# A change to a kernel

A Trainium2 kernel in raw Bass. Each change is traced through the code before it is run; then its result is given, and at the end why.

## The inputs

From the reference program:

~~~python
D_MODEL = 1024
BATCH = 1
SEQ = 256
DEPTH = 1
D_RNN = D_MODEL
N_RNN_BLOCKS = 8
RNN_BLOCK = D_RNN // N_RNN_BLOCKS
RNN_CONV_W = 4
LRU_C = 8.0
D_CONF = D_MODEL
CONF_CONV_W = 31
N_GROUPS = 4
EXPERTS_PER_GROUP = 8
N_EXPERTS = N_GROUPS * EXPERTS_PER_GROUP
TOP_K_IN_GROUP = 2
D_EXPERT = 256
RMS_EPS = 1e-6
LN_EPS = 1e-5
SPLITS = (D_RNN, 2 * D_RNN, 2 * D_RNN + D_CONF, 2 * D_RNN + 2 * D_CONF,
          2 * D_RNN + 2 * D_CONF + D_MODEL)
D_IN_PROJ = 2 * D_RNN + 2 * D_CONF + 2 * D_MODEL
kernel_name = "hawk_conformer_hmoe_block"
_drawn_inputs = setup_inputs
def setup_inputs(seed: int = 0) -> dict:
    key = jax.random.key(seed)
    ks = jax.random.split(key, 24)
    f32 = jnp.float32
    L = DEPTH
    def nrm(k, shape, scale):
        return jax.random.normal(k, shape, f32) * scale
    a0 = jax.random.uniform(ks[6], (L, D_RNN), f32, 0.9, 0.999)
    return {
        "x": jax.random.normal(ks[0], (BATCH, SEQ, D_MODEL), f32),
        "g_mix": 1.0 + nrm(ks[1], (L, D_MODEL), 0.01),
        "w_in": nrm(ks[2], (L, D_MODEL, D_IN_PROJ), D_MODEL ** -0.5),
        "rnn_conv_w": nrm(ks[3], (L, RNN_CONV_W, D_RNN), RNN_CONV_W ** -0.5),
        "rnn_conv_b": nrm(ks[4], (L, D_RNN), 0.01),
        "lru_w_r": nrm(ks[5], (L, N_RNN_BLOCKS, RNN_BLOCK, RNN_BLOCK), RNN_BLOCK ** -0.5),
        "lru_b_r": nrm(ks[7], (L, N_RNN_BLOCKS, RNN_BLOCK), 0.01),
        "lru_w_i": nrm(ks[8], (L, N_RNN_BLOCKS, RNN_BLOCK, RNN_BLOCK), RNN_BLOCK ** -0.5),
        "lru_b_i": nrm(ks[9], (L, N_RNN_BLOCKS, RNN_BLOCK), 0.01),
        "lru_a_param": jnp.log(a0) - jnp.log1p(-a0),
        "w_rnn_out": nrm(ks[10], (L, D_RNN, D_MODEL), D_RNN ** -0.5),
        "conf_conv_w": nrm(ks[11], (L, CONF_CONV_W, D_CONF), CONF_CONV_W ** -0.5),
        "conf_conv_b": nrm(ks[12], (L, D_CONF), 0.01),
        "conf_ln_g": 1.0 + nrm(ks[13], (L, D_CONF), 0.01),
        "conf_ln_b": nrm(ks[14], (L, D_CONF), 0.01),
        "w_conf_out": nrm(ks[15], (L, D_CONF, D_MODEL), D_CONF ** -0.5),
        "w_out": nrm(ks[16], (L, D_MODEL, D_MODEL), D_MODEL ** -0.5),
        "g_ffn": 1.0 + nrm(ks[17], (L, D_MODEL), 0.01),
        "w_group_router": nrm(ks[18], (L, D_MODEL, N_GROUPS), D_MODEL ** -0.5),
        "b_group_router": nrm(ks[19], (L, N_GROUPS), 0.01),
        "w_expert_router": nrm(ks[20], (L, D_MODEL, N_EXPERTS), D_MODEL ** -0.5),
        "b_expert_router": nrm(ks[21], (L, N_EXPERTS), 0.01),
        "w_gate": nrm(ks[22], (L, N_EXPERTS, D_MODEL, D_EXPERT), D_MODEL ** -0.5),
        "w_up": nrm(ks[23], (L, N_EXPERTS, D_MODEL, D_EXPERT), D_MODEL ** -0.5),
        "w_down": nrm(jax.random.fold_in(key, 99), (L, N_EXPERTS, D_EXPERT, D_MODEL), D_EXPERT ** -0.5),
        "g_final": 1.0 + nrm(jax.random.fold_in(key, 100), (D_MODEL,), 0.01),
    }
def setup_inputs(seed=0):
    import zlib
    import numpy as np
    out = dict(_drawn_inputs(seed))
    spreads = {}
    factors = {'g_mix': 12.03,
     'rnn_conv_b': 8.801,
     'lru_b_r': 36.98,
     'lru_b_i': 29.551,
     'conf_ln_g': 200.0,
     'conf_ln_b': 200.0,
     'b_group_router': 21.568,
     'b_expert_router': 64.0,
     'g_final': 181.31,
     'conf_conv_b': 8.0,
     'g_ffn': 8.0}
    for name, (base, spread) in spreads.items():
        noise = np.random.default_rng([zlib.crc32(name.encode()), seed]).standard_normal(out[name].shape)
        drawn = base * np.exp(spread * noise) if base else spread * noise
        out[name] = __import__('jax').numpy.asarray(drawn.astype(out[name].dtype))
    for name, factor in factors.items():
        out[name] = (out[name] * factor).astype(out[name].dtype)
    return out
~~~

## The kernel

This version passes the check below. Parts that the changes do not touch are left out, as marked.

~~~python
import itertools
from contextlib import ExitStack
import concourse.bass as bass
from concourse import mybir
F32 = mybir.dt.float32
F32R = mybir.dt.float32r
BF16 = mybir.dt.bfloat16
I32 = mybir.dt.int32
ALU = mybir.AluOpType
ACT = mybir.ActivationFunctionType
ENG = mybir.EngineType
AX = mybir.AxisListType.X
P = 128
T = 256
TC = T // P
D = 1024
KC = D // P
CONVW = 31
# ... lines 19 to 22 left out
NG = 4
NE = 32
PER_GROUP = NE // NG
FE = 256
FC = FE // P
SLOTS = 64
QUAD = 4
PANEL = 2048
# ... lines 31 to 52 stand in the diff
FIXED_UNITS = FIXED // QUAD * QUAD_UNITS
SPAN_UNITS = NE // QUAD // SPANS * QUAD_UNITS
def rows_quad(quad):
# ... lines 56 to 81 stand in the diff
R_GMIX, R_RCB, R_RCW, R_BR, R_BI, R_A, R_CCB, R_LNG, R_LNB, R_GFFN, R_CCW = 0, 1, 2, 6, 7, 8, 9, 10, 11, 12, 13
NROW = R_CCW + CONVW
def bcast(ap, axis, n):
    shape = list(ap.shape)
    shape[axis] = n
    return ap.broadcast_to(shape)
def build(nc, x, g_mix, w_in, rnn_conv_w, rnn_conv_b, lru_w_r, lru_b_r, lru_w_i, lru_b_i, lru_a_param,
          w_rnn_out, conf_conv_w, conf_conv_b, conf_ln_g, conf_ln_b, w_conf_out, w_out, g_ffn,
          w_group_router, b_group_router, w_expert_router, b_expert_router, w_gate, w_up, w_down,
          g_final, out):
    stack = ExitStack()
    mixer_mem = ExitStack()
    def sb(name, shape, dt=F32, where=None):
        return (where or stack).enter_context(nc.sbuf_tensor(name, shape, dt))
# ... lines 96 to 101 left out
    def sem(name):
        return stack.enter_context(nc.semaphore(name))
    with stack:
        ps = stack.enter_context(nc.psum_tensor("ps", [P, 8, 512], F32))
        with ExitStack() as alias:
            ring = sb("ring", [P, 2 * LOW, PANEL], F32, alias)
        ring_r = sb("ring_r", [P, 2 * LOW, PANEL], F32R)
        with ExitStack() as alias:
# ... lines 110 to 134 stand in the diff
        capacity = sb("capacity", [P, MAX_ROUNDS - 1])
        selT = sb("selT", [P, 2, T], F32R)
        wslot = sb("wslot", [P, 2])
        ssp = sb("ssp", [P, TC, SEG])
        u_hi = sb("u_hi", [P, KC, T], F32R, mixer_mem)
        u_lo = sb("u_lo", [P, KC, T], F32R, mixer_mem)
        MIXER = [("bufB", 0), ("bufG", 0), ("cpad", CONVW - 1), ("bufC", 0), ("bufD", 0), ("gateB", 0),
                 ("bufA", RNNW - 1), ("gateA", 0)]
        with ExitStack() as alias:
            bufB, bufG, cpad, bufC, bufD, gateB, bufA, gateA = (
                sb(name, [P, KC, T + pad], F32, alias) for name, pad in MIXER)
        _, bufG_r, cpad_r, bufC_r, _, _, bufA_r, gateA_r = (
            sb(name + "_r", [P, KC, T + pad], F32R, mixer_mem) for name, pad in MIXER)
        vecs = bufB[0:NROW, 0:4, :].rearrange("p a b -> p (a b)")
        gmix = bufD[0:KC, 0, 0:P]
        diag = bufG[:, 0, :]
# ... lines 151 to 173 stand in the diff
        sgate = sb("sgate", [P, FE], F32, moe_mem)
# ... lines 175 to 182 stand in the diff
        router_in = sem("router_in")
        gffn_in = sem("gffn_in")
        gfin_in = sem("gfin_in")
        mixw_full = [sem(f"mixw_full{i}") for i in range(SEG)]
        ex_full = [sem(f"ex_full{i}") for i in range(RING)]
# ... lines 188 to 245 left out
        act_hT = sem("act_hT")
        dve_gw = sem("dve_gw")
        pe_logit = sem("pe_logit")
# ... lines 249 to 256 stand in the diff
        dve_mask = sem("dve_mask")
        dve_rank = sem("dve_rank")
        pe_rankT = sem("pe_rankT")
        dve_comb = sem("dve_comb")
# ... lines 261 to 268 left out
        pe_gather = sem("pe_gather")
        act_xslot = sem("act_xslot")
# ... lines 271 to 308 left out
        group_ps = ps[:, 7, T + TC * (NG + NE):T + TC * (NG + NE) + TC * NG].rearrange("p (t g) -> p t g", t=TC)
# ... lines 310 to 314 left out
            return ps[:, m % LRU_BANKS, 0:T]
        def gate_acc(i, j):
            return ps[:, 4 + i % 2, j * T:(j + 1) * T]
# ... lines 318 to 332 stand in the diff
        def pairs_done(b):
            return block_experts(b)[0] // 2 if b < BLOCKS else PAIRS
        def slot_kn(t, s):
            return t[:, s, :].rearrange("p (k n) -> p k n", k=KC)
        param_rows = [(R_GMIX, g_mix), (R_CCW, conf_conv_w[0]), (R_RCW, rnn_conv_w[0]), (R_RCB, rnn_conv_b),
                      (R_CCB, conf_conv_b), (R_GFFN, g_ffn),
                      (R_BR, lru_b_r.rearrange("l h j -> l (h j)")),
# ... lines 340 to 371 stand in the diff
                else:
                    sp.wait_ge(pe_down, pair + (2 if part == DOWN_ROWS else second + 1))
            def placed(at):
                return nc.values_load(order_e[0:1, bass.ds(at, 1)], engines=[ENG.SP], min_val=0, max_val=NE - 1)
            order = [(seg, p) for p in range(SEG) for seg in (SEG_CVAL, SEG_CGATE)]
            order += [(seg, p) for seg in (SEG_RNN, SEG_GELU, SEG_GA, SEG_GB, 6, 7, 8) for p in range(SEG)]
            for k in range(NMIX):
                if k >= SEG:
                    sp.wait_ge(pe_chunk, KC + 2 * (k - SEG + 1))
                seg, p = order[k]
                if seg < 6:
                    src = win_v[:, :, seg * D + p * PN: seg * D + (p + 1) * PN]
                else:
                    src = tail_v[seg - 6][:, :, p * PN:(p + 1) * PN]
# ... lines 386 to 390 left out
                else:
                    sp.dma_start(slot_kn(ring, MIX_SLOT + k % SEG), src).then_inc(mixw_full[k % SEG], 16)
                if k == HALVED - 1:
                    for r, v in param_parts:
                        sp.dma_start(vecs[r:r + v.shape[0], :], v).then_inc(vec_in, 16)
                if k == 5:
                    for w, v in enumerate((lru_w_r, lru_w_i)):
                        sp.dma_start(lruw[:, w, :, :], v[0].rearrange("h i j -> i h j")).then_inc(lruw_in, 16)
                if k == K_GB:
                    sp.dma_start(wrt[:, :, 0:NG], rows_by_chunk(w_group_router[0])).then_inc(router_in, 16)
# ... lines 401 to 424 stand in the diff
                experts = unit_places(n) if n < FIXED_UNITS else [placed(e) for e in unit_places(n)]
                place_free(0, n)
                load_unit(n, experts=experts)
            sp.wait_ge(rounds_ready, 1)
            n_rounds = nc.values_load(rounds[0:1, 0:1], engines=[ENG.SP], min_val=1, max_val=MAX_ROUNDS)
            with loop(ENG.SP, 1, n_rounds * SPANS) as i:
                for n in range(SPAN_UNITS):
                    experts = [placed(i % SPANS * (NE // SPANS) + e) for e in unit_places(n)]
                    place_free(i, n)
                    load_unit(n, experts=experts)
            sp.wait_ge(pe_gu, n_rounds * PAIRS)
            sp.dma_start(gfin, bcast(g_final.rearrange("(a d) -> a d", a=1), 0, P)).then_inc(gfin_in, 16)
            for tc in range(TC):
                for half in range(2):
                    cols = slice(half * D // 2, (half + 1) * D // 2)
                    if (tc, half) == LAST_OUT:
                        sp.wait_ge(gp_out, 1)
                    else:
                        sp.wait_ge(dve_out, 2 * tc + half + 1)
                    sp.dma_start(out_v[:, tc, cols], hres[:, tc, cols]).then_inc(out_done, 16)
            sp.wait_ge(out_done, 16 * 2 * TC)
        @block.gpsimd
        def _(gp):
            n = [0]
            def link(ins):
                n[0] += 1
                ins.then_inc(gp_step, 1)
                gp.wait_ge(gp_step, n[0])
            link(gp.memset(ident[:, :], 0.0))
            link(gp.memset(ones[:, :], 1.0))
            link(gp.affine_select(out=ident[:, :], in_=ident[:, :], compare_op=ALU.not_equal, fill=1.0, base=0,
                                  pattern=[[-1, P]], channel_multiplier=1))
            gp.memset(stat[:, 21:22], RMS_EPS).then_inc(gp_eps, 1)
            link(gp.memset(ones_b[:, :], 1.0))
            link(gp.affine_select(out=tri_b[:, :], in_=ones_b[:, :], compare_op=ALU.is_gt, fill=0.0, base=0,
                                  pattern=[[1, P]], channel_multiplier=-1))
            link(gp.memset(stat[:, 20:21], LN_EPS))
            link(gp.memset(bufA[:, :, 0:RNNW - 1], 0.0))
            link(gp.memset(cpad[:, :, 0:CONVW - 1], 0.0))
            link(gp.iota(iota_s[:, :], pattern=[[1, SLOTS]], base=1, channel_multiplier=0,
                         allow_small_or_imprecise_dtypes=True))
            link(gp.iota(desc[:, :], pattern=[[-1, NE]], base=NE, channel_multiplier=0,
                         allow_small_or_imprecise_dtypes=True))
            for kind, width in enumerate((SLOTS, SLOTS // 2)):
# ... lines 469 to 480 stand in the diff
                    link(gp.memset(place_slots[:, GROUP_PLACE[u]:GROUP_PLACE[u + 1]], float(SLOTS)))
            rank_first = 0
            for first, last in RANK_PLACES:
                link(gp.iota(place_d[:, first:last], pattern=[[-1, last - first]], base=NE - rank_first,
                             channel_multiplier=0, allow_small_or_imprecise_dtypes=True))
                rank_first += last - first
            link(gp.iota(capacity[:, :], pattern=[[SLOTS // 2, MAX_ROUNDS - 1]], base=SLOTS // 2, channel_multiplier=0,
                         allow_small_or_imprecise_dtypes=True))
            link(gp.iota(place_k[:, 0:1], pattern=[[0, 1]], base=0, channel_multiplier=1,
                         allow_small_or_imprecise_dtypes=True))
            link(gp.memset(place_k[:, 1:2], -1.0))
            link(gp.affine_select(out=place_k[:, 1:2], in_=place_k[:, 1:2], compare_op=ALU.is_ge, fill=0.0,
                                  base=-FIXED, pattern=[[0, 1]], channel_multiplier=1))
            link(gp.iota(place_k[:, 2:3], pattern=[[0, 1]], base=NE, channel_multiplier=-1,
                         allow_small_or_imprecise_dtypes=True))
            gp.affine_select(out=place_k[:, 2:3], in_=place_k[:, 2:3], compare_op=ALU.is_ge, fill=float(NE - FIXED),
                             base=FIXED, pattern=[[0, 1]], channel_multiplier=-1).then_inc(gp_place, 1)
            for k in POOL_LO:
                gp.wait_ge(act_whi, SPLIT.index(k) + 1)
                for part in range(WLO_PARTS):
                    cols = slice(part * PANEL // WLO_PARTS, (part + 1) * PANEL // WLO_PARTS)
# ... lines 502 to 513 stand in the diff
        @block.scalar
        def _(act):
            act.dma_start(gmix, g_mix.rearrange("a (c p) -> (a c) p", p=P)).then_inc(gmix_in, 16)
# ... lines 517 to 526 left out
            act.activation(stat[:, 4:6], stat[:, 0:2], ACT.Sqrt, scale=1.0 / D, bias=stat[:, 21:22]).then_inc(act_std, 1)
            act.wait_ge(dve_gmix, 1)
            for c in range(KC):
                act.wait_ge(pe_uT, c // 2 + 1)
                act.activation(actT[:, c, :], ps[:, 4 + c // 2, c % 2 * T:(c % 2 + 1) * T], ACT.Copy,
                               scale=lsc[:, 6, c:c + 1]).then_inc(act_xg, 1)
            for b in range(4):
                act.wait_ge(dve_uT, b + 1)
                act.activation(uT_pair(u_hi, b), uT_pair(u_full, b), ACT.Copy).then_inc(act_evac, 2)
# ... lines 536 to 544 left out
            def weight_hi(k):
                act.wait_ge(mixw_full[k % SEG], 16 * (k // SEG + 1))
                act.activation(ring_r[:, HI_SLOT + k % SEG, :], ring[:, MIX_SLOT + k % SEG, :], ACT.Copy
                               ).then_inc(act_whi, 1)
            def take_panel(k, func, dst, chunks=(0, 1)):
                for m in [2 * k + j for j in chunks]:
                    c = m % KC
                    act.wait_ge(pe_chunk, KC + m + 1)
                    act.activation(dst[:, c, 0:T], ps[:, m % 4, 0:T], func).then_inc(act_evac, 1)
# ... lines 554 to 666 left out
            act.activation(lnw[:, 2, :], ps[:, 5, 0:T], ACT.Sqrt, scale=1.0 / D, bias=stat[:, 20:21]).then_inc(act_sq, 1)
# ... lines 668 to 670 left out
            for h, half in enumerate(C_HALVES):
                for c in C_CHUNKS[h]:
                    act.activation(bufC[:, c, :], cpad[:, c, CONVW - 1:], ACT.Silu, scale=par[:, c, R_LNG:R_LNG + 1],
                                   bias=par[:, c, R_LNB:R_LNB + 1]).then_inc(act_silu, 1)
                act.wait_ge(act_silu, (h + 1) * KC // 2)
                act.activation(cpad_r[:, half, 0:T], bufC[:, half, :], ACT.Copy).then_inc(act_split, 1)
# ... lines 677 to 679 left out
            for p in range(SEG):
                weight_hi(K_YB + 2 + p)
                for c in (2 * p, 2 * p + 1):
                    act.wait_ge(dve_yb, 2 * c + 2)
                    act.activation(bufA_r[:, c, 0:T], gateA[:, c, :], ACT.Copy).then_inc(act_split, 1)
# ... lines 685 to 694 left out
            def take_hT(p):
                for c in (2 * p, 2 * p + 1):
                    act.wait_ge(pe_hT, c + 1)
                    act.activation(actT[:, c, :], ps[:, c % 2, 0:T], ACT.Copy).then_inc(act_hT, 1)
            ready(ACT.Sqrt, 1)
            for p in range(SEG):
# ... lines 701 to 705 left out
            take_hT(SEG - 1)
            act.wait_ge(dve_rstd2, 1)
            act.wait_ge(dve_hg, 2 * SEG)
# ... lines 709 to 719 stand in the diff
            act.activation(stat[:, 2:4], stat[:, 8:10], ACT.Exp).then_inc(act_rexp, 1)
            def weighted_hi(pair, downs, weights):
                act.wait_ge(pe_down, downs)
                act.wait_ge(dve_ws, weights)
                act.activation(y_hi[:, :], ps[:, 6:8, :].rearrange("p a b -> p (a b)"), ACT.Copy,
                               scale=wslot[:, pair:pair + 1]).then_inc(act_yhi, 1)
            count = count_register(ENG.Activation)
            with loop(ENG.Activation, 0, count) as r:
# ... lines 728 to 744 stand in the diff
                        if pair == 0:
                            weighted_hi(0, r * PAIRS + pairs_done(2 * u + 1), r * NE + 2 * pairs_done(2 * u + 1))
                act.wait_ge(dve_ws, (r + 1) * NE)
                for half in range(2):
                    act.wait_ge((pe_down_half, pe_down)[half], (r + 1) * PAIRS)
                    act.activation(y_hi[:, half * 512:(half + 1) * 512], ps[:, 6 + half, :], ACT.Copy,
                                   scale=wslot[:, 1:2]).then_inc(act_yhi, 1)
# ... lines 752 to 758 stand in the diff
            act.wait_ge(act_fssq, 1)
            act.activation(stat[:, 4:5], stat[:, 0:1], ACT.Sqrt, scale=1.0 / D, bias=stat[:, 21:22]).then_inc(act_fstd, 1)
            act.wait_ge(dve_fin, 1)
            act.activation(stat[:, 5:6], stat[:, 1:2], ACT.Sqrt, bias=stat[:, 21:22]).then_inc(act_fstd, 1)
            act.wait_ge(dve_fin, 3)
            act.activation(last_cols, ps[:, 3, :], ACT.Copy, scale=stat[:, 7:8]).then_inc(act_last, 1)
        @block.vector
        def _(v):
# ... lines 767 to 771 left out
            def link(ins):
                v.wait_ge(dve_step, step(ins))
            def weight_lo(k):
                v.wait_ge(act_whi, SPLIT.index(k) + 1)
                v.tensor_tensor(ring_r[:, MIX_SLOT + k % SEG, :], ring[:, MIX_SLOT + k % SEG, :],
                                ring_r[:, HI_SLOT + k % SEG, :].bitcast(F32), ALU.subtract).then_inc(dve_wlo, 1)
            def operand_lo(count, lo, full, hi):
                v.wait_ge(act_split, count - 1)
                v.tensor_tensor(lo, full, hi.bitcast(F32), ALU.subtract).then_inc(dve_split, 1)
# ... lines 781 to 801 left out
            for half, hi_sem, lo_sem in ((0, act_whi_early, dve_wlo_early), (1, act_whi, dve_wlo)):
                cols = slice(half * PANEL // 2, (half + 1) * PANEL // 2)
                v.wait_ge(hi_sem, 1)
                v.tensor_tensor(ring_r[:, MIX_SLOT + 1, cols], ring[:, MIX_SLOT + 1, cols],
                                ring_r[:, HI_SLOT + 1, cols].bitcast(F32), ALU.subtract).then_inc(lo_sem, 1)
            v.wait_ge(pe_par, 1)
            v.tensor_copy(par[:, :, :].rearrange("p k r -> p (k r)"), par_ps).then_inc(par_ready, 1)
# ... lines 809 to 881 left out
            def sum_chunks(src):
                v.tensor_reduce(lnw[:, 1, :], src.rearrange("p c t -> p t c"), AX, ALU.add).then_inc(dve_chunks, 1)
# ... lines 884 to 889 left out
            for h, half in enumerate(C_HALVES):
                cols = slice(h * D, (h + 1) * D)
# ... lines 892 to 908 left out
            v.tensor_tensor(centred, centred, bcast(lnw[:, 0:1, :], 1, KC), ALU.mult).then_inc(dve_norm, 1)
# ... lines 910 to 914 left out
            for p in range(SEG):
# ... lines 916 to 921 left out
                    operand_lo(6 + c, gateA_r[:, c, :], gateA[:, c, :], bufA_r[:, c, 0:T])
                weight_lo(K_YB + 2 + p)
            def ffn_gain(p):
# ... lines 925 to 931 stand in the diff
                for tc in range(TC):
                    v.wait_ge(pe_wout, 2 * p + tc + 1)
                    hcol = hres[:, tc, p * PN:(p + 1) * PN]
                    v.tensor_tensor(hcol, hcol, ps[:, 4 + tc, 0:PN], ALU.add).then_inc(dve_h, 1)
                if p == 1:
                    v.wait_ge(gffn_in, 16)
                    v.wait_ge(router_in, 64)
                    for c in range(KC):
                        v.tensor_scalar(wrt[:, c, :], wrt[:, c, :], par[:, c, R_GFFN:R_GFFN + 1], None, ALU.mult
# ... lines 941 to 944 left out
            v.wait_ge(act_ssq, TC + 2 * SEG)
            link(v.tensor_reduce(stat[:, 0:2], ssp[:, :, :], AX, ALU.add))
            v.tensor_scalar(stat[:, 2:4], stat[:, 0:2], 1.0 / D, RMS_EPS, ALU.mult, ALU.add).then_inc(dve_var, 1)
# ... lines 948 to 953 left out
            for tc in range(TC):
                last = step(v.scalar_tensor_tensor(out=logit_ps[:, tc, :], in0=ps[:, 2 + tc, 0:NG + NE],
                                                   scalar=stat[:, 6 + tc:7 + tc], in1=brt[:, :],
                                                   op0=ALU.mult, op1=ALU.add))
            v.wait_ge(dve_step, last)
# ... lines 959 to 966 left out
            is_top, q_e, first, rest, rank_in, q_2 = (route_ps[:, a, :, :] for a in (0, 1, 2, 3, 4, 1))
            kept, first_in, second = (rt[:, a, :, :] for a in (4, 11, 8))
# ... lines 969 to 975 left out
            v.tensor_tensor(rt[:, 0, :, 0:NG], gl, bcast(col(12), 2, NG), ALU.subtract).then_inc(dve_route, 1)
# ... lines 977 to 1015 left out
            for tc in range(TC):
                last = step(v.scalar_tensor_tensor(out=rank_in[:, tc, :], in0=ps[:, 6, NE * tc:NE * (tc + 1)],
# ... lines 1018 to 1021 left out
            def fill_sel(u, ranks):
                first, n = group_places(u)
# ... lines 1024 to 1160 left out
        def _(pe):
# ... lines 1162 to 1223 left out
            def split_panel(k, x_hi, x_lo, before, operand=None):
# ... lines 1225 to 1229 left out
                for m in (2 * k, 2 * k + 1):
                    before(m)
                    cols = slice((m % 2) * P, (m % 2 + 1) * P)
# ... lines 1233 to 1283 left out
            def h_transposes(p):
                for c in (2 * p, 2 * p + 1):
                    if c >= 2:
                        pe.wait_ge(act_hT, c - 1)
                    for tc in range(TC):
                        pe.wait_ge(dve_h, 2 * p + tc + 1)
                        last = pe.transpose(ps[:, c % 2, tc * P:(tc + 1) * P], hres[:, tc, c * P:(c + 1) * P],
                                            ident[:, :])
                    last.then_inc(pe_hT, 1)
            def logits(p):
                for c in (2 * p, 2 * p + 1):
                    pe.wait_ge(act_hT, c + 1)
                    for tc in range(TC):
                        last = pe.matmul(ps[:, 2 + tc, 0:NG + NE], actT[:, c, tc * P:(tc + 1) * P], wrt[:, c, :],
# ... lines 1298 to 1318 left out
            logits(SEG - 1).then_inc(pe_logit, 1)
            pe.wait_ge(gp_step, 16)
            pe.wait_ge(gp_place, 1)
            for b in range(4):
# ... lines 1323 to 1326 left out
                last = pe.matmul(ps[:, b, :], ident[:, :], hres[:, b // 2, b % 2 * 512:(b % 2 + 1) * 512],
                                 start=True, stop=False, skip_group_check=True)
            last.then_inc(pe_h_in, 1)
# ... lines 1330 to 1339 left out
            for tc in range(TC):
                last = pe.transpose(ps[0:NE, 7, tc * P:(tc + 1) * P], rt[:, 11, tc, :], ident[:, :])
            last.then_inc(pe_rankT, 1)
            keep_warm(1)
            def place_ranks():
# ... lines 1345 to 1347 left out
                for tc in range(TC):
                    pe.matmul(ranks_ps[:, tc * NE:(tc + 1) * NE], rankT0[:, tc * P:(tc + 1) * P],
                              place[:, 2, :], start=True, stop=True)
                pe.matmul(rankT_ps, place[:, 2, :], rankT0[:, :], start=True, stop=True).then_inc(pe_place, 1)
            def scatter(pair, y, halves=(0, 1), stop=False):
                for nn in halves:
                    for tc in range(TC):
                        last = pe.matmul(ps[:, 2 * tc + nn, :], selT[:, pair, tc * P:(tc + 1) * P],
# ... lines 1356 to 1379 stand in the diff
                    b = 2 * u + pair
                    first, count = block_experts(b)
                    width = P // count
                    if pair == 1:
                        pe.wait_ge(act_hidT, g * 2 + 1)
                    seconds = range(2) if count == QUAD else (pair,)
                    at_end = u == GROUPS - 1 and pair == 1
                    if at_end:
                        pe.wait_ge(dve_selT, g + 1)
# ... lines 1389 to 1410 stand in the diff
                                         start=(tc == 0), stop=(tc == TC - 1))
                    last.then_inc(pe_ws, 1)
                    if pair == 1:
                        pe.wait_ge(dve_selT, g + 1)
                    if b:
                        scatter(1 - pair, y_hi)
                    pe.wait_ge(dve_hid, g * 2 + (pair + 1))
                    for f in range(FC):
                        last = pe.transpose(ps[:, 4, f * P:(f + 1) * P], hid[:, f * P:(f + 1) * P], ident[:, :])
                    last.then_inc(pe_hidT, 1)
                    if b:
                        scatter(1 - pair, y_lo)
# ... lines 1423 to 1444 stand in the diff
                                                 start=(f == 0), stop=(f == FC - 1), skip_group_check=True)
                            if f == FC - 1:
                                last.then_inc((pe_down_half, pe_down)[nn], count // 2)
            count = count_register(ENG.PE)
            with loop(ENG.PE, 0, count) as i:
# ... lines 1450 to 1454 left out
                for half in range(2):
                    pe.wait_ge(act_yhi, i * ROUND_COPIES + (BLOCKS + half))
                    scatter(1, y_hi, halves=(half,))
                for half in range(2):
                    pe.wait_ge(dve_ylo, i * ROUND_COPIES + (BLOCKS + half))
# ... lines 1460 to 1464 left out
def kernel(**inputs):
# ... lines 1466 to 1470 left out
    for name in _INS:
        a = np.ascontiguousarray(inputs[name])
        arrays[f"in_{name}"] = a
        args.append(nc.dram_tensor(f"in_{name}", a.shape, mybir.dt.from_np(a.dtype), kind="ExternalInput").ap())
# ... lines 1475 to 1479 left out
~~~

## The check

Each version is built for the chip and then run in the instruction-level simulator with its race detector on. The run must end, and the outputs must be finite and agree with the reference within bounds. A version can fail by a data race, a semaphore race, a deadlock, NaN or inf, wrong values, a read of memory that it has not written, or a refusal by the build. The simulator fills memory that was never written with NaN and refuses most reads of bytes that still belong to an earlier tile.

## Change 1, to the kernel above

~~~diff
--- before.py
+++ after.py
@@ -31,22 +31,21 @@
 PN = PANEL // KC
 SEG = D // PN
 NMIX = 9 * SEG
-UNITS = 6
-RING = 10
+RING = 22
 PAIRS = NE // 2
-WIDE_GROUP = (False, True, False, True, False)
+WIDE_GROUP = (False, False, True, True, False)
 WIDE_EXPERTS = QUAD * sum(WIDE_GROUP)
 NEXT = 2 * QUAD
 GROUPS = len(WIDE_GROUP)
 BLOCKS = 2 * GROUPS
 GROUP_PLACE = [0, *itertools.accumulate(QUAD if wide else 2 * QUAD for wide in WIDE_GROUP)]
 FIXED = 8
-RANK_PLACES = [(0, 8), (8, 12), (20, 24), (12, 20), (24, 32)]
+RANK_PLACES = [(0, 8), (16, 24), (8, 16), (24, 32)]
 NARROW_FIXED = slice(0, FIXED)
 ROUND_COPIES = BLOCKS + 1
 LAST_OUT = (TC - 1, 1)
 MAX_ROUNDS = T // (SLOTS // 2)
-QUAD_UNITS = 6
+QUAD_UNITS = 12
 ROWS_QUAD = 3
 GATE, UP, DOWN_ROWS, DOWN = range(4)
 SPANS = 2
@@ -56,26 +55,28 @@
     return quad % (SPAN_UNITS // QUAD_UNITS) == ROWS_QUAD
 def quad_part(n):
     quad, m = divmod(n, QUAD_UNITS)
-    return quad, (GATE, UP, DOWN_ROWS if rows_quad(quad) else DOWN)[m // 2], m % 2
+    return quad, (GATE, UP, DOWN_ROWS if rows_quad(quad) else DOWN)[m // 4], m // 2 % 2, m % 2
 def unit_places(n):
-    quad, part, second = quad_part(n)
+    quad, part, second, j = quad_part(n)
     if part == DOWN_ROWS:
-        return [QUAD * quad + j for j in range(QUAD)]
-    return [QUAD * quad + 2 * second + j for j in range(2)]
+        return [QUAD * quad + 2 * j, QUAD * quad + 2 * j + 1]
+    return [QUAD * quad + 2 * second + j]
 def landed(n):
-    return sum(16 * (4 if quad_part(m)[1] == DOWN_ROWS else 2) for m in range(n % RING, n + 1, RING))
+    return sum(16 * len(unit_places(m)) for m in range(n % RING, n + 1, RING))
 def last_in(slot):
     return slot + (SPAN_UNITS - 1 - slot) // RING * RING
 def group_places(u):
     return GROUP_PLACE[u], GROUP_PLACE[u + 1] - GROUP_PLACE[u]
 SECOND = 512.0
 LOW = 6
+HIGH = 18
+GAIN_PLACE, OUT_PLACE = RING - 2, RING - 1
 K_RNN, K_GELU, K_GA, K_GB, K_YA, K_YB, K_WOUT = (n * SEG for n in range(2, 9))
 SPLIT = list(range(1, NMIX))
 POOL_LO = list(range(2, K_YB + 1)) + [K_WOUT + 2, K_WOUT + 3]
 DVE_LO = [k for k in SPLIT if k not in POOL_LO]
 HI_SLOT, MIX_SLOT = SEG, 2 * SEG
-GFIN_SLOT = 4
+GFIN_SLOT = 8
 HALVED = 2
 LRU_BANKS = 6
 WLO_PARTS = 2
@@ -110,25 +111,17 @@
             hres = sb("hres", [P, TC, D], F32, alias)
             actT = sb("actT", [P, KC, T], F32, alias)
         extra = sb("extra", [P, 2, PANEL])
-        with ExitStack() as alias:
-            hidT = sb("hidT", [P, FC, P], F32, alias)
-            place = sb("place", [NE, 3, NE], F32, alias)
-        par = sb("par", [P, KC, NROW])
         ident = sb("ident", [P, P])
         ones = sb("ones", [P, P])
         tri_b = sb("tri_b", [P, P], BF16)
         ones_b = sb("ones_b", [P, P], BF16)
-        with ExitStack() as alias:
-            rankT0 = sb("rankT0", [NE, T], F32, alias)
-            order_e = sb("order_e", [1, NE], I32, alias)
-        wrt = sb("wrt", [P, KC, NG + NE])
-        brt = sb("brt", [P, NG + NE])
+        order_e = sb("order_e", [1, NE], I32)
         stat = sb("stat", [P, 22])
         rounds = sb("rounds", [P, 1], I32)
         iota_s = sb("iota_s", [P, SLOTS])
         desc = sb("desc", [P, NE])
         slot_no = sb("slot_no", [P, 2])
-        block_row = sb("block_row", [NE, BLOCKS, P], BF16)
+        ident_b = sb("ident_b", [NE, NE], BF16)
         place_k = sb("place_k", [NE, 3])
         place_d = sb("place_d", [NE, NE])
         place_slots = sb("place_slots", [P, NE + NEXT])
@@ -151,23 +144,27 @@
         lruw = gateB[:, :, :].rearrange("p (w a) (h j) -> p w (a h) j", w=2, h=2)
         lsc = sb("lsc", [P, 8, KC], F32, mixer_mem)
         lnw = sb("lnw", [P, 3, T], F32, mixer_mem)
+        par = sb("par", [P, KC, NROW], F32, mixer_mem)
+        wrt = sb("wrt", [P, KC, NG + NE], F32, mixer_mem)
+        brt = sb("brt", [P, NG + NE], F32, mixer_mem)
         mixer_mem.close()
         moe_mem = stack
-        ring_high = sb("ring_high", [P, 2 * (RING - 1 - LOW), PANEL], F32, moe_mem)
+        ring_high = sb("ring_high", [P, HIGH - 2 * LOW, PANEL], F32, moe_mem)
         rank = sb("rank", [P, TC, NE + NEXT], F32, moe_mem)
         comb_hl = sb("comb_hl", [P, TC, NE, 2], F32R, moe_mem)
         place_c = sb("place_c", [NE, 3], F32, moe_mem)
         with ExitStack() as alias:
             gffn = sb("gffn", [P, D], F32, alias)
-        hn_hi = sb("hn_hi", [P, TC, D], F32R, moe_mem)
-        with ExitStack() as alias:
-            hg = sb("hg", [P, TC, D], F32, alias)
-        hn_lo = sb("hn_lo", [P, TC, D], F32R, moe_mem)
-        xslot = sb("xslot", [P, KC, QUAD * SLOTS], F32, moe_mem)
+        ring_gain = sb("ring_gain", [P, PANEL], F32, moe_mem)
+        hn = sb("hn", [P, TC, D], F32, moe_mem)
+        ring_out = sb("ring_out", [P, PANEL], F32, moe_mem)
+        xslot = sb("xslot", [P, KC, P], F32, moe_mem)
         with ExitStack() as alias:
             rt = sb("rt", [P, 12, TC, NE], F32, alias)
             logit = sb("logit", [P, TC, NG + NE], F32, alias)
+            place = sb("place", [NE, 3, NE], F32, alias)
             mask = sb("mask", [P, TC, NE], BF16, alias)
+            rankT0 = sb("rankT0", [NE, T], F32, alias)
         y_hi = sb("y_hi", [P, D], F32R, moe_mem)
         y_lo = sb("y_lo", [P, D], F32R, moe_mem)
         sel = sb("sel", [P, TC, QUAD * SLOTS], F32R, moe_mem)
@@ -175,8 +172,9 @@
         with ExitStack() as alias:
             secondT = sb("secondT", [NE, T], F32, alias)
         hid = sb("hid", [P, FE], F32, moe_mem)
+        hidT = sb("hidT", [P, FC, P], F32, moe_mem)
         rankT = sb("rankT", [NE, T], BF16, moe_mem)
-        gfin = ring[:, 2 * GFIN_SLOT, 0:D]
+        gfin = ring[:, GFIN_SLOT, 0:D]
         x_in = [sem(f"x_in{tc}") for tc in range(TC)]
         vec_in = sem("vec_in")
         lruw_in = sem("lruw_in")
@@ -249,8 +247,6 @@
         dve_rstd2 = sem("dve_rstd2")
         dve_hg = sem("dve_hg")
         act_scaled = sem("act_scaled")
-        act_hn = sem("act_hn")
-        gp_hn = sem("gp_hn")
         dve_route = sem("dve_route")
         act_rexp = sem("act_rexp")
         pe_rank = sem("pe_rank")
@@ -318,15 +314,22 @@
         def rnn_acc(i, j):
             return ps[:, 4 + i % 2, j * T:(j + 1) * T]
         u_full = bufC
+        GATHERS = KC // 2 + 2
+        def first_gather(c):
+            return ps[:, 4 + c % 2, 0:2 * P]
         def uT_pair(t, b):
             return t[:, 2 * b:2 * b + 2, :].rearrange("p a b -> p (a b)")
         def by_stride(row):
             return row.rearrange("p (k a) -> p a k", k=KC)
         def unit(n):
             u = n % RING
-            if u == RING - 1:
-                return extra
-            return ring[:, 2 * u:2 * u + 2, :] if u < LOW else ring_high[:, 2 * (u - LOW):2 * (u - LOW) + 2, :]
+            if u == GAIN_PLACE:
+                return ring_gain[:, :]
+            if u == OUT_PLACE:
+                return ring_out[:, :]
+            if u >= HIGH:
+                return extra[:, u - HIGH, :]
+            return ring[:, u, :] if u < 2 * LOW else ring_high[:, u - 2 * LOW, :]
         def block_experts(b):
             first, n = group_places(b // 2)
             return first + b % 2 * n // 2, n // 2
@@ -340,32 +343,31 @@
                       (R_BI, lru_b_i.rearrange("l h j -> l (h j)")), (R_A, lru_a_param),
                       (R_LNG, conf_ln_g), (R_LNB, conf_ln_b)]
         param_parts = [(r + a, v[a:min(a + 16, v.shape[0]), :]) for r, v in param_rows for a in range(0, v.shape[0], 16)]
-        last_cols = xslot[:, 4:6, :].rearrange("p a b -> p (a b)")
+        last_cols = hn[:, 1, 0:512]
         moments = logit[:, 0, 0:12].rearrange("p (h a) -> p h a", h=2)
         block = stack.enter_context(nc.Block())
         @block.sync
         def _(sp):
             for tc in range(TC):
                 sp.dma_start(hres[:, tc, :], x_v[:, tc, :]).then_inc(x_in[tc], 16)
-            def load_unit(n, quarters=range(4), experts=None):
-                _, part, second = quad_part(n)
+            def load_unit(n, experts=None):
+                _, part, second, _ = quad_part(n)
                 experts = experts or unit_places(n)
                 dst, full = unit(n), ex_full[n % RING]
-                for quarter in quarters:
-                    j = quarter // 2
-                    if part == DOWN_ROWS:
-                        src = w_down[0, bass.ds(experts[quarter], 1), :, :].rearrange("a (f p) n -> p (a f) n", p=P)
-                        sp.dma_start(dst[:, j, quarter % 2 * D:(quarter % 2 + 1) * D], src[:, second, :]).then_inc(full, 16)
-                    elif quarter % 2 == 0:
-                        src = {GATE: w_gate, UP: w_up, DOWN: w_down}[part][0, bass.ds(experts[j], 1), :, :]
-                        sp.dma_start(dst[:, j, :], src.rearrange("a (p k) n -> p (a k n)", p=P)).then_inc(full, 16)
+                if part == DOWN_ROWS:
+                    for j in range(2):
+                        src = w_down[0, bass.ds(experts[j], 1), :, :].rearrange("a (f p) n -> p (a f) n", p=P)
+                        sp.dma_start(dst[:, j * D:(j + 1) * D], src[:, second, :]).then_inc(full, 16)
+                else:
+                    src = {GATE: w_gate, UP: w_up, DOWN: w_down}[part][0, bass.ds(experts[0], 1), :, :]
+                    sp.dma_start(dst, src.rearrange("a (p k) n -> p (a k n)", p=P)).then_inc(full, 16)
             def place_free(span, n):
                 if n >= RING:
                     n -= RING
                 else:
                     n = last_in(n)
                     span -= 1
-                quad, part, second = quad_part(n)
+                quad, part, second, _ = quad_part(n)
                 pair = span * (PAIRS // SPANS) + 2 * quad
                 if part < DOWN_ROWS:
                     sp.wait_ge((pe_gu_half, pe_gu)[part], pair + second + 1)
@@ -401,24 +403,29 @@
                     sp.dma_start(wrt[:, :, NG:], rows_by_chunk(w_expert_router[0])).then_inc(router_in, 16)
                     sp.dma_start(brt[:, 0:NG], bcast(b_group_router, 0, P)).then_inc(router_in, 16)
                     sp.dma_start(brt[:, NG:], bcast(b_expert_router, 0, P)).then_inc(router_in, 16)
-                if K_RNN <= k < K_GA:
-                    load_unit((k - K_RNN) // 4, ((k - K_RNN) % 4,))
-                if K_YB - 1 <= k < K_WOUT - 1:
-                    load_unit(LOW, (k - K_YB + 1,))
+                if K_RNN <= k < K_GA and (k - K_RNN) % 2 == 0:
+                    load_unit((k - K_RNN) // 2)
+                if k in (K_YB - 1, K_YB + 1):
+                    load_unit(2 * LOW + (k - K_YB + 1) // 2)
                 if K_WOUT - 1 <= k <= K_WOUT:
                     if k == K_WOUT - 1:
                         sp.wait_ge(dve_chunks, 2)
-                    load_unit(LOW + 1, (2 * (k - K_WOUT + 1),))
+                    load_unit(2 * LOW + 2 + k - K_WOUT + 1)
             sp.wait_ge(pe_chunk, KC + 8 * KC)
             sp.wait_ge(dve_yb, 1)
             sp.dma_start(gffn[:, :], bcast(g_ffn, 0, P)).then_inc(gffn_in, 16)
-            load_unit(LOW + 2)
-            for p in (1, 3):
+            for n in (2 * LOW + 4, 2 * LOW + 5):
+                load_unit(n)
+            for p in range(SEG):
                 sp.wait_ge(pe_wout, 2 * (p + 1))
-                for s in (HI_SLOT + p, MIX_SLOT + p):
-                    load_unit(s // 2)
+                for n in (HI_SLOT + p, MIX_SLOT + p):
+                    load_unit(n)
+            load_unit(OUT_PLACE)
+            sp.wait_ge(dve_hg, 2 * SEG)
+            load_unit(GAIN_PLACE)
             sp.wait_ge(pe_h_in, 1)
-            load_unit(RING - 1)
+            for n in (HIGH, HIGH + 1):
+                load_unit(n)
             for n in range(RING, SPAN_UNITS):
                 if n == FIXED_UNITS:
                     sp.wait_ge(dve_order, 1)
@@ -469,12 +476,9 @@
                 for first in range(0, P, width):
                     link(gp.iota(slot_no[first:first + width, kind:kind + 1], pattern=[[0, 1]], base=1,
                                  channel_multiplier=1, allow_small_or_imprecise_dtypes=True))
-            link(gp.memset(block_row[:, :, :], 0.0))
-            for b in range(BLOCKS):
-                first, count = block_experts(b)
-                rows = block_row[:, b, :].rearrange("q (h s) -> q h s", h=count)
-                link(gp.affine_select(out=rows, in_=rows, compare_op=ALU.not_equal, fill=1.0, base=-first,
-                                      pattern=[[-1, count], [0, P // count]], channel_multiplier=1))
+            link(gp.memset(ident_b[:, :], 0.0))
+            link(gp.affine_select(out=ident_b[:, :], in_=ident_b[:, :], compare_op=ALU.not_equal, fill=1.0, base=0,
+                                  pattern=[[-1, NE]], channel_multiplier=1))
             link(gp.memset(place_slots[:, :], float(SLOTS // 2)))
             for u in range(GROUPS):
                 if WIDE_GROUP[u]:
@@ -502,12 +506,6 @@
                     gp.tensor_tensor(ring_r[:, MIX_SLOT + k % SEG, cols], ring[:, MIX_SLOT + k % SEG, cols],
                                      ring_r[:, HI_SLOT + k % SEG, cols].bitcast(F32), ALU.subtract
                                      ).then_inc(gp_wlo, 1)
-            for half in range(2):
-                cols = slice(half * D // 2, (half + 1) * D // 2)
-                for tc in range(TC):
-                    gp.wait_ge(act_hn, half * TC + tc + 1)
-                    gp.tensor_tensor(hn_lo[:, tc, cols], hg[:, tc, cols], hn_hi[:, tc, cols].bitcast(F32),
-                                     ALU.subtract).then_inc(gp_hn, 1)
             gp.wait_ge(gfin_in, 16)
             gp.wait_ge(act_last, 1)
             gp.tensor_tensor(hres[:, TC - 1, 512:], last_cols, gfin[:, 512:], ALU.mult).then_inc(gp_out, 1)
@@ -709,11 +707,8 @@
             for half in range(2):
                 cols = slice(half * D // 2, (half + 1) * D // 2)
                 for tc in range(TC):
-                    act.activation(hg[:, tc, cols], hg[:, tc, cols], ACT.Copy, scale=stat[:, 6 + tc:7 + tc]
+                    act.activation(hn[:, tc, cols], hn[:, tc, cols], ACT.Copy, scale=stat[:, 6 + tc:7 + tc]
                                    ).then_inc(act_scaled, 1)
-                for tc in range(TC):
-                    act.wait_ge(act_scaled, half * TC + tc + 1)
-                    act.activation(hn_hi[:, tc, cols], hg[:, tc, cols], ACT.Copy).then_inc(act_hn, 1)
             act.wait_ge(dve_route, 1)
             act.activation(rt[:, 1, :, 0:NG], rt[:, 0, :, 0:NG], ACT.Exp).then_inc(act_rexp, 1)
             act.wait_ge(dve_route, 2)
@@ -728,17 +723,25 @@
                 for u in range(GROUPS):
                     g = r * GROUPS + u
                     for c in range(KC // 2):
-                        act.wait_ge(pe_gather, g * (KC // 2) + (c + 1))
-                        act.activation(xslot[:, 2 * c:2 * c + 2, :].rearrange("p a b -> p (a b)"), ps[:, 4 + c % 2, :],
+                        act.wait_ge(pe_gather, g * GATHERS + (c + 1))
+                        act.activation(xslot[:, 2 * c:2 * c + 2, :].rearrange("p a b -> p (a b)"), first_gather(c),
                                        ACT.Copy).then_inc(act_xslot, 1)
+                    def second_slots(half):
+                        act.wait_ge(pe_gather, g * GATHERS + (KC // 2 + 1 + half))
+                        act.activation(xslot[:, KC // 2 * half:KC // 2 * (half + 1), :].rearrange("p a b -> p (a b)"),
+                                       ps[:, 7, :], ACT.Copy).then_inc(act_xslot, 1)
                     if u:
                         weighted_hi(1, r * PAIRS + pairs_done(2 * u), r * NE + 2 * pairs_done(2 * u))
                     for pair in range(2):
                         act.wait_ge(pe_gu, r * PAIRS + pairs_done(2 * u + pair + 1))
                         act.activation(sgate[:, :], ps[:, 4, 0:FE], ACT.Silu).then_inc(act_sg, 1)
+                        if pair == 0:
+                            second_slots(0)
                         act.wait_ge(pe_hidT, g * 2 + (pair + 1))
                         act.activation(hidT[:, :, :].rearrange("p a b -> p (a b)"), ps[:, 4, 0:FE], ACT.Copy
                                        ).then_inc(act_hidT, 1)
+                        if pair == 0:
+                            second_slots(1)
                         if u == 0 and pair == 0:
                             act.wait_ge(rounds_ready, 1)
                             nc.regs_mov(count, nc.values_load(rounds[0:1, 0:1], engines=[ENG.Activation], min_val=1, max_val=MAX_ROUNDS))
@@ -752,7 +755,7 @@
             n_rounds = nc.snap(count, min_val=1, max_val=MAX_ROUNDS)
             ready(ACT.Sqrt, 2)
             act.wait_ge(pe_scat, n_rounds * (2 * ROUND_COPIES))
-            act.activation(xslot[:, 0:4, :].rearrange("p a b -> p (a b)"),
+            act.activation(hn[:, 0, :],
                            ps[:, 0:2, :].rearrange("p a b -> p (a b)"), ACT.Square,
                            accum_out=stat[:, 0:1]).then_inc(act_fssq, 1)
             act.wait_ge(gp_eps, 1)
@@ -925,7 +928,7 @@
                 for tc in range(TC):
                     v.wait_ge(dve_h, 2 * p + tc + 1)
                     cols = slice(p * PN, (p + 1) * PN)
-                    v.tensor_tensor(by_stride(hg[:, tc, :])[:, cols.start // KC:cols.stop // KC, :],
+                    v.tensor_tensor(by_stride(hn[:, tc, :])[:, cols.start // KC:cols.stop // KC, :],
                                     hres[:, tc, cols].rearrange("p (a k) -> p a k", k=KC),
                                     gffn[:, cols].rearrange("p (a k) -> p a k", k=KC), ALU.mult).then_inc(dve_hg, 1)
             for p in range(SEG):
@@ -1356,24 +1359,32 @@
                                          y[:, nn * 512:(nn + 1) * 512], start=False, stop=stop,
                                          skip_group_check=True)
                 last.then_inc(pe_scat, 1)
-            pe.wait_ge(gp_hn, TC)
+            pe.wait_ge(act_scaled, TC)
             def mixture_step(i, u):
                 g = i * GROUPS + u
-                def block_unit(b, part, second):
+                def block_unit(b, part, second, j):
                     n = block_experts(b)[0] // QUAD * QUAD_UNITS
-                    n += [quad_part(n + m)[1:] for m in range(QUAD_UNITS)].index((part, second))
+                    n += [quad_part(n + m)[1:] for m in range(QUAD_UNITS)].index((part, second, j))
                     span, n = i * SPANS + n // SPAN_UNITS, n % SPAN_UNITS
                     pe.wait_ge(ex_full[n % RING], span * landed(last_in(n % RING)) + landed(n))
                     return unit(n)
+                def gather(dst, pair, c):
+                    for tc in range(TC):
+                        last = pe.matmul(dst, hn[:, tc, c * P:(c + 1) * P],
+                                         sel[:, tc, pair * P:(pair + 1) * P].bitcast(F32),
+                                         start=(tc == 0), stop=(tc == TC - 1))
+                    return last
+                def second_slots(half):
+                    for c in range(KC // 2 * half, KC // 2 * (half + 1)):
+                        last = gather(ps[:, 7, c % 4 * P:(c % 4 + 1) * P], 1, c)
+                    last.then_inc(pe_gather, 1)
                 pe.wait_ge(dve_sel, g + 1)
                 for c in range(KC):
                     if c >= 4 and c % 2 == 0:
-                        pe.wait_ge(act_xslot, g * (KC // 2) + (c // 2 - 1))
+                        pe.wait_ge(act_xslot, g * GATHERS + (c // 2 - 1))
                     if c == KC // 2:
-                        pe.wait_ge(gp_hn, 2 * TC)
-                    for t, (part, tc) in enumerate([(a, b) for a in (hn_hi, hn_lo) for b in range(TC)]):
-                        last = pe.matmul(ps[:, 4 + c // 2 % 2, c % 2 * T:(c % 2 + 1) * T], part[:, tc, c * P:(c + 1) * P],
-                                         sel[:, tc, :], start=(t == 0), stop=(t == 2 * TC - 1))
+                        pe.wait_ge(act_scaled, 2 * TC)
+                    last = gather(first_gather(c // 2)[:, c % 2 * P:(c % 2 + 1) * P], 0, c)
                     if c % 2:
                         last.then_inc(pe_gather, 1)
                 for pair in range(2):
@@ -1389,22 +1400,25 @@
                     for part in (GATE, UP):
                         if at_end:
                             keep_warm((24, 28)[part])
-                        w = [block_unit(b, part, second).rearrange("p a (k n) -> p a k n", n=FE) for second in seconds]
+                        w = []
                         for k in range(KC):
                             if pair == 0 and part == 0 and k in (0, KC - 2):
-                                pe.wait_ge(act_xslot, g * (KC // 2) + KC // 2 - (k == 0))
+                                pe.wait_ge(act_xslot, g * GATHERS + KC // 2 - (k == 0))
                             for j in range(count):
+                                if k == 0:
+                                    w.append(block_unit(b, part, seconds[j // 2], j % 2).rearrange("p (k n) -> p k n", n=FE))
                                 last = pe.matmul(ps[width * j:width * (j + 1), 4, part * FE:(part + 1) * FE],
-                                                 xslot[:, k, pair * P + j * width:pair * P + (j + 1) * width],
-                                                 w[j // 2][:, j % 2, k, :], start=(k == 0), stop=(k == KC - 1),
+                                                 xslot[:, k, j * width:(j + 1) * width],
+                                                 w[j][:, k, :], start=(k == 0), stop=(k == KC - 1),
                                                  skip_group_check=True)
                         last.then_inc((pe_gu_half, pe_gu)[part], count // 2)
                         if u == pair == part == 0:
                             place_ranks()
-                    if pair == 0:
-                        pe.wait_ge(dve_comb, 1)
                     if b:
                         pe.wait_ge(dve_ylo, i * ROUND_COPIES + b)
+                    if pair == 0:
+                        second_slots(0)
+                        pe.wait_ge(dve_comb, 1)
                     for tc in range(TC):
                         last = pe.matmul(ps[:, 6, 0:2 * count], sel[:, tc, pair * P:(pair + 1) * P],
                                          comb_hl[:, tc, first:first + count, :].rearrange("p a b -> p (a b)"),
@@ -1423,22 +1437,32 @@
                     if pair == 0:
                         pe.wait_ge(dve_rankT, 1)
                         for a in range(2):
-                            last = pe.matmul(ps[:, 5, a * T:(a + 1) * T], block_row[:, 2 * u + a, :], rankT[:, :],
-                                             start=True, stop=True)
+                            e, n = block_experts(2 * u + a)
+                            for j in range(n):
+                                last = pe.matmul(ps[P // n * j:P // n * (j + 1), 5, a * T:(a + 1) * T],
+                                                 bcast(ident_b[:, e + j:e + j + 1], 1, P // n), rankT[:, :],
+                                                 start=True, stop=True, skip_group_check=True)
                         last.then_inc(pe_bc, 1)
+                        pe.wait_ge(act_xslot, g * GATHERS + (KC // 2 + 1))
+                        second_slots(1)
                     pe.wait_ge(act_hidT, g * 2 + (pair + 1))
                     pe.wait_ge(dve_ws, i * NE + 2 * pairs_done(b + 1))
                     by_pair = not rows_quad(first // QUAD)
-                    if by_pair:
-                        w = [block_unit(b, DOWN, second)[:, j, :] for second in seconds for j in range(2)]
+                    w = []
                     for f in range(FC):
                         if not by_pair:
-                            rows = block_unit(b, DOWN_ROWS, f)
-                            w = [rows[:, (first + j) % QUAD // 2, (first + j) % 2 * D:((first + j) % 2 + 1) * D]
-                                 for j in range(count)]
+                            w = []
                         at = f * D if by_pair else 0
                         for nn in range(2):
+                            if pair == f == 0 and nn == 1:
+                                pe.wait_ge(act_xslot, (g + 1) * GATHERS)
                             for j in range(count):
+                                if len(w) == j:
+                                    if by_pair:
+                                        w.append(block_unit(b, DOWN, seconds[j // 2], j % 2))
+                                    else:
+                                        e = (first + j) % QUAD
+                                        w.append(block_unit(b, DOWN_ROWS, f, e // 2)[:, e % 2 * D:(e % 2 + 1) * D])
                                 last = pe.matmul(ps[width * j:width * (j + 1), 6 + nn, :],
                                                  hidT[:, f, width * j:width * (j + 1)],
                                                  w[j][:, at + nn * 512:at + (nn + 1) * 512],
~~~

### Trace

1. The diff, in order.
 - Constants: RING 10→22, QUAD_UNITS 6→12, WIDE_GROUP and RANK_PLACES reordered, HIGH, GAIN_PLACE=20, OUT_PLACE=21.
 - Unit functions: one expert panel per unit; `landed` counts `unit_places`.
 - SBUF: `par`, `wrt`, `brt` enter the mixer region; `order_e` stands alone; `block_row` becomes `ident_b`; `hn` replaces `hn_hi`/`hg`/`hn_lo`; `xslot` halves; `ring_gain` and `ring_out` are new; `place` and `rankT0` move under `y_hi`/`y_lo`.
 - Semaphores: `act_hn` and `gp_hn` go; `pe_gather` and `act_xslot` count 6 per group.
 - SP: loads are split per unit. GpSimd: `ident_b` is set up, `hn_lo` work goes.
 - ACT: one scaling pass, two `second_slots` copies from bank 7, final scratch in `hn`.
 - DVE: the gain product goes to `hn`.
 - PE: fp32 gathers, bank 7 gathers, broadcasts from `ident_b`, units fetched lazily.

2. Unit numbering. For n=47: quad 3, m=11, DOWN_ROWS, second 1, j 1. `unit_places` gives experts 14 and 15; the load takes `src[:, 1, :]`. PE asks `block_unit(b, DOWN_ROWS, f, e // 2)` and slices `e % 2 * D`, which matches. A wide block (first=18, pair=1) uses `seconds[0]`=1 and j=0,1, giving units 50, 51, 54, 55, 58, 59; these are experts 18 and 19.

3. Does every slot get a first load? Slots 0–3 come at K_RNN with even offsets, 12–15 around K_YB and K_WOUT, 16–17 after `dve_yb`, 4–11 in the `pe_wout` loop, then 21, 20, 18, 19. That is all 22. FIXED_UNITS=24, so units 22 and 23 load before `dve_order` and all first loads are fixed experts.

4. Semaphore totals. Slot 3 carries units 3, 25, 47 per span: 16+16+32=64, and `last_in(3)`=47 gives `landed`=64. Slot 4 carries 4 and 26: 32. PE waits for `span * total + landed(n)`. `place_free` keeps a refill behind the former occupant's last use, so two fills of one slot never overlap. A DOWN_ROWS unit waits for both its DMAs, the full 32.

5. Deadlock on slot order? Unit 24 waits for `dve_order`, which needs `place_ranks` after block 0's gates; those need units 0–3. Block 5 needs units up to 59, while the unit held back by its gate (50) is 72. PE never needs a unit beyond the one SP is stuck on.

6. Place order. GROUP_PLACE=[0,8,16,20,24,32]; wide places are 16–23, and RANK_PLACES serves (16,24) right after the fixed eight. The four ranges tile 0–31 once.

7. GpSimd counts. `pe.wait_ge(gp_step, 16)`: up to `desc` there are 10 links, `slot_no` adds 2+4, total 16. `ident_b` comes later but precedes `gp_place`, which PE waits for. The constant stands.

8. SBUF layout from the mixer base, in bytes. Mixer: bufC 41920–50112, bufD –58304, gateB –66496, bufA –74784, gateA –82976, lsc –83232, lnw –86304, par –87712, wrt –88864, brt –89008. MoE: ring_high 0–49152, ring_gain about 50016–58208, hn –66400, ring_out –74592, xslot –78688, y_hi –82784, y_lo –86880, sel –88928, sgate –89952, hid –90976, hidT –92000, rankT –92512. The old MoE end was about 87392, so the top grows 5120, while persistent tensors shrink about 7120. Space falls.

9. Are the new DMA targets free? `ring_out` waits for `pe_wout` 8: every wout matmul is done, hence every split feeding it and, by PE order, the K_YA reads of `bufA_r`. `ring_gain` covers `gffn`; SP waits for `dve_hg` 8, the last `gffn` read. The square scratch of the FFN norm is in left-out lines, so a clash with bufA, brt or wrt cannot be excluded there.

10. `rt`, `logit`, `place`, `mask`, `rankT0` take 78688–83584, over dead gateA, lsc and the start of lnw. `y_hi` first comes after `pe_down`, behind `place_ranks` in PE order and behind `dve_comb`. `sel` covers most of par and all of wrt; it is filled after routing, hence after `pe_logit`. `brt` is read in the logit step, while the printed `sgate` write waits for `pe_gu`.

11. `hn`. ACT scales in place: `act_scaled` reaches 2 for columns 0–511, then 4. PE waits TC=2 for c<4 and 4 at c==4. Both gather operands are now fp32, with `sel` bitcast, so no low part is lost.

12. Gather copies. PE c=4 waits for g·6+1, c=6 for g·6+2; gate k=0 waits for g·6+3, freeing bank 4, and k=6 for g·6+4. Output and input of each copy are 256 columns wide.

13. Is `xslot` overwritten under a reader? The ACT `second_slots(0)` waits for `pe_gather` g·6+5, issued after gate/up. The Trainium skill's tensor engine page says matmuls complete in program order, so those reads ended. Half 1 waits for g·6+6. PE reads pair 1 only after `act_xslot` (g+1)·6, demanded at pair 0, f=0, nn=1, before bank 7 takes down output.

14. ACT against PE as a cycle: ACT does silu, half 0, hidT, half 1. PE does gate/up, half 0, hid transposes, waits for half 0's copy, issues half 1, waits for hidT, then for half 1's copy. Each wait is met by an earlier item.

15. Bank 7 before half 0: for b>0, `dve_ylo` i·11+b now stands first. For i>0, b=0, the previous round's tail waited for both halves. For i=b=0, `place_ranks` has just run, and the `dve_comb` wait now comes after `second_slots(0)`. Do `ranks_ps` or `rankT_ps` lie in bank 7? Their definitions are left out. Bank 5 would be safe, as `dve_rankT` guards it; in bank 7 it would be a race. Open.

16. Broadcast matmuls. Stationary is a step-0 column [32, 32 or 64] in bf16 and moving is `rankT` bf16; outputs start at 32j or 64j in bank 5. The PSUM page says `first_mm` clears only written quadrants, and nothing accumulates here. Bank 5's gather copy was waited for at k=6. Row e of `rankT` reaches each expert's partitions, as `block_row` did.

17. The end. `gfin` is slot 8; its last unit, 30, is an UP panel, covered by `pe_gu` n_rounds·PAIRS. `hn` scratch is written after the final `pe_scat`, behind all gathers. GpSimd reads `last_cols` after `act_last`. The removed GpSimd waits guarded only the removed subtraction.

18. Weighing. No printed line shows a fault. The riskiest printed access is the reuse of `xslot` and bank 7 for pair 1, closed by `pe.wait_ge(act_xslot, (g + 1) * GATHERS)`. What remains is the rank tiles' bank in the first block and the hidden scratch, either of which would be a race. A pass is the likelier forecast.

Verdict before the run: it passes the check (chance of passing: 66 in 100).

### Result

The version passed the check. It also gave the right result on a Trainium2 chip.

## Why change 1 passed

A near version read memory that it had not written, or went out of bounds:

~~~text
RuntimeError: Attempt to read data for sbuf tensor ident (id: 13) accessed memory that's potentially conflicting with
  - hidT (line 96, 
~~~

From that version to this one:

~~~diff
--- before.py
+++ after.py
@@ -112,7 +112,4 @@
             actT = sb("actT", [P, KC, T], F32, alias)
         extra = sb("extra", [P, 2, PANEL])
-        with ExitStack() as alias:
-            hidT = sb("hidT", [P, FC, P], F32, alias)
-            place = sb("place", [NE, 3, NE], F32, alias)
         ident = sb("ident", [P, P])
         ones = sb("ones", [P, P])
@@ -166,4 +163,5 @@
             rt = sb("rt", [P, 12, TC, NE], F32, alias)
             logit = sb("logit", [P, TC, NG + NE], F32, alias)
+            place = sb("place", [NE, 3, NE], F32, alias)
             mask = sb("mask", [P, TC, NE], BF16, alias)
             rankT0 = sb("rankT0", [NE, T], F32, alias)
@@ -175,4 +173,5 @@
             secondT = sb("secondT", [NE, T], F32, alias)
         hid = sb("hid", [P, FE], F32, moe_mem)
+        hidT = sb("hidT", [P, FC, P], F32, moe_mem)
         rankT = sb("rankT", [NE, T], BF16, moe_mem)
         gfin = ring[:, GFIN_SLOT, 0:D]
~~~

The weak place is where `hidT` lives. In the earlier kernel, `hidT` (1024 bytes per partition) and `place` (384) sat in an `alias` stack that closed at once. The next tensor, `par` (8 × 44 × 4 = 1408 bytes), took exactly those bytes, and that overlap protected `ident`.

This change moves `par` into `mixer_mem`. With the alias kept, `ident` (512 bytes) and `ones` (512) would fall under `hidT`, and `tri_b` and part of `ones_b` under `place`. Every block writes `hidT`, yet `pe.transpose(ps[:, 4, f * P:(f + 1) * P], hid[:, f * P:(f + 1) * P], ident[:, :])` still needs the identity. The near version's message names this pair: a read of `ident` that conflicts with `hidT`. The rule, that such a read is refused, comes from the check and the message; the overlap comes from the code.

This version drops the alias. `hidT = sb("hidT", [P, FC, P], F32, moe_mem)` gives it bytes of its own after `hid`, about 90976 to 92000 from the mixer base, beyond the mixer's end near 89008. `place` goes into the alias with `rt`, below `y_hi` and `y_lo`. Which access in the near version failed first is not shown, because the message is cut. The near version on a chip: not run.

The trace in hindsight. The forecast was right. It rested on steps 8 to 14, but the case that the near run exposes was not argued. Step 8 places `hidT` correctly and never notes that the old alias would have put it on `ident` once `par` left.

Step 8 is false in "persistent tensors shrink about 7120. Space falls": `par` 1408, `wrt` 1152, `brt` 144 and `block_row` 2560 leave, while `ident_b` 64 and `order_e` 128 arrive. That is 5072 net, against 5120 of growth, so space rises by about 48 bytes before padding.

Steps 9 and 15 left open the norm scratch and the bank of `ranks_ps` and `rankT_ps`, whose lines are left out. The race detector's clean run settles both for this version in the simulator; the correct chip result agrees.

Step 2 calls 14, 15, 18 and 19 experts. They are places: from unit 24 on, SP turns each place into an expert with `placed(e)`, which reads `order_e`. The unit numbers in that step are right.

To carry over. When a tensor is moved out of a region that a closed alias stack overlays, recompute which tensor now starts on the aliased bytes and whether it is still read after the aliased one is written.
